# A change to a kernel

A Trainium2 kernel in raw Bass. Each change is traced through the code before it is run; then its result is given, and at the end why.

## The inputs

From the reference program:

~~~python
D_MODEL = 1024
BATCH = 1
SEQ = 256
DEPTH = 2
CHUNK = 64
Q_BLOCK = 128
P_DIM = 256
MLA_HEADS = 8
MLA_NOPE = 64
MLA_ROPE = 32
MLA_V = 64
Q_LORA = 256
KV_LORA = 256
ROPE_BASE = 10000.0
SB_HEADS = 8
SB_DIM = 64
FOX_HEADS = 16
FOX_DIM = 64
D_FF = ((-(-8 * D_MODEL // 3)) + 255) // 256 * 256
DEEPNORM_ALPHA = (2.0 * DEPTH) ** 0.25
DEEPNORM_BETA = (8.0 * DEPTH) ** -0.25
N_EVEN = (DEPTH + 1) // 2
N_ODD = DEPTH // 2
IN_A = Q_LORA + KV_LORA + MLA_ROPE
IN_B = 3 * SB_HEADS * SB_DIM
IN_C = 3 * FOX_HEADS * FOX_DIM + FOX_HEADS
MIX_A = MLA_HEADS * MLA_V + SB_HEADS * SB_DIM
MIX_C = FOX_HEADS * FOX_DIM
DEPTH_2 = 1
D_MIX = D_MODEL
RET_HEADS = 4
RET_DK = 128
RET_DV = 128
RET_CHUNK = 128
NSA_HEADS = 8
NSA_KV_GROUPS = 2
NSA_HPG = NSA_HEADS // NSA_KV_GROUPS
NSA_DH = 64
CMP_LEN = 32
CMP_STRIDE = 16
CMP_HID = 256
SEL_BLOCK = 64
SEL_TOPN = 16
WINDOW = 512
FORCED_SCORE = 1e9
ROPE_THETA = 10000.0
PEER_HEADS = 8
PEER_NKEYS = 128
PEER_TOPK = 16
PEER_DQ = 256
def setup_inputs(seed=0):
    out = dict(first_inputs(seed))
    for name, value in second_inputs(seed + 1).items():
        if name != "x":
            out[name + "_2"] = value
    return out
def setup_inputs(seed=0):
    import zlib
    import numpy as np
    out = dict(_drawn_inputs(seed))
    spreads = {}
    factors = {'a_q_norm': 8.0,
     'a_kv_norm': 8.0,
     'ple_b_gate': 8.0,
     'b_ada_2': 3.448,
     'g_norm_mix_2': 8.0,
     'pe_cmp_k_2': 8.0,
     'pe_cmp_v_2': 8.0,
     'w_cmp_k1_2': 3.569,
     'b_cmp_k1_2': 8.0,
     'w_cmp_k2_2': 3.546,
     'b_cmp_v1_2': 40.966,
     'g_norm_ffn_2': 7.647,
     'g_norm_final_2': 7.789}
    for name, (base, spread) in spreads.items():
        noise = np.random.default_rng([zlib.crc32(name.encode()), seed]).standard_normal(out[name].shape)
        drawn = base * np.exp(spread * noise) if base else spread * noise
        out[name] = __import__('jax').numpy.asarray(drawn.astype(out[name].dtype))
    for name, factor in factors.items():
        out[name] = (out[name] * factor).astype(out[name].dtype)
    return out
~~~

## The kernel

This version passes the check below. Parts that the changes do not touch are left out, as marked.

~~~python
from contextlib import ExitStack
import numpy as np
import concourse.bass as bass
from concourse import mybir
F32 = mybir.dt.float32
F32R = mybir.dt.float32r
U32 = mybir.dt.uint32
ALU = mybir.AluOpType
ACT = mybir.ActivationFunctionType
AX = mybir.AxisListType
ENG = mybir.EngineType
P = 128
S = 256
NT = S // P
D = 1024
KD = D // P
HALF = 512
F = 2816
KF = F // P
ALPHA = 4.0 ** 0.25
NH = 8
DH = 64
FOXH = 16
CHUNK = 64
NOPE, ROPE = 64, 32
QKD = NOPE + ROPE
RH, RDK = 4, 128
NCB = (S - 32) // 16 + 1
# ... lines 29 to 32 left out
LEAD = 32
# ... lines 34 to 37 left out
BIG = 1.0e30
TINY = float(np.finfo(np.float32).tiny)
KEEP = {}
# ... lines 41 to 57 left out
class Lane:
    def __init__(self, nc, engine, name):
        self.e, self.sem, self.n, self.seen = engine, nc.alloc_semaphore(f"{name}_done"), 0, {}
    def did(self, instruction):
        instruction.then_inc(self.sem, 1)
        self.n += 1
        return (self.sem, self.n)
    def wait(self, *results):
        for r in results:
            if r is None:
                continue
            sem, value = r
            if self.seen.get(id(sem), 0) < value:
                self.e.wait_ge(sem, value)
                self.seen[id(sem)] = value
def build(nc, a, out):
# ... lines 74 to 76 left out
    T, C, V, G = pe.e, act.e, dve.e, pool.e
    lanes = (pe, act, dve, pool)
    base = ExitStack()
    def barrier(who=lanes):
        for lane in who:
            lane.wait(*[(o.sem, o.n) for o in lanes if o.n], used_to_now())
    def release():
        barrier((act, dve, pool))
    def sb(stack, name, shape, dt=F32):
        return stack.enter_context(nc.sbuf_tensor(name, shape, dt))
    def load(engine, dst, src, name):
        sem = nc.alloc_semaphore(f"ld_{name}")
        engine.dma_start(dst, src).then_inc(sem, 16)
        return (sem, 16)
    bank = [base.enter_context(nc.psum_tensor(f"bank{i}", [P, HALF], F32))[:, :] for i in range(8)]
# ... lines 92 to 94 left out
    xh = sb(base, "xh", [P, KD, S], F32R)
    xl = sb(base, "xl", [P, KD, S], F32R)
# ... lines 97 to 99 left out
    mod = sb(base, "mod", [P, 6 * KD])
    gains = sb(base, "gains", [P, 2 * KD])
    nhalf = sb(base, "nhalf", [P, 4])
    ident = keep[:, slice(*KEEP["ident"])]
    iota = keep[:, slice(*KEEP["iota"])]
    ones = keep[:, slice(*KEEP["ones"])]
    def vcol(name, k=0, n=1):
        return vec[:, VEC[name][0] + k:VEC[name][0] + k + n]
# ... lines 108 to 113 left out
    def load_piece(slot, q):
        src = stream[bass.ds(q, 1)].rearrange("a p n -> (a p) n")
        sp.dma_start(ring[slot][:, :], src).then_inc(landed[slot], 16)
# ... lines 117 to 128 left out
    def split(q, i=None, low=V):
# ... lines 130 to 134 left out
        C.activation(wh[q % AHEAD][:, :], ring[slot][:, :], ACT.Copy).then_inc(s_high, 1)
        low.wait_ge(s_high, s + (q + 1))
        low.tensor_tensor(wl[q % AHEAD][:, :], ring[slot][:, :], wh[q % AHEAD][:, :],
                          ALU.subtract).then_inc(s_low, 1)
    def piece_ops(q, s, products):
        T.wait_ge(s_low, s + (q + 1))
        products(wh[q % AHEAD], wl[q % AHEAD]).then_inc(s_used, 1)
    def step(products, low=V):
        q = pos["q"]
        piece_ops(q, 0, products)
        if q + AHEAD < pieces:
            split(q + AHEAD, low=low)
        pos["q"] = q + 1
        ada_step()
        return (s_used, q + 1)
    def mm3(o, left, right, start, stop):
        T.matmul(o, left[0], right[0], start=start, stop=False, skip_group_check=True)
        T.matmul(o, left[0], right[1], start=False, stop=False, skip_group_check=True)
        return T.matmul(o, left[1], right[0], start=False, stop=stop, skip_group_check=True)
    operand = {"ready": []}
    def need_x(k):
        if operand["ready"]:
            pe.wait(operand["ready"][k // 2])
    def project(left, nk, dst, width=HALF, need=None):
        per = PIECE // width
        for k0 in range(0, nk, per):
            def products(h, l, k0=k0):
                for kk in range(min(per, nk - k0)):
                    k = k0 + kk
                    if left[0] is xh:
                        need_x(k)
                    if need:
                        need(k)
                    for t in range(NT):
                        ts = slice(t * P, (t + 1) * P)
                        last = mm3(dst[t], (left[0][:, k, ts], left[1][:, k, ts]),
                                   (h[:, kk * width:(kk + 1) * width], l[:, kk * width:(kk + 1) * width]),
                                   k == 0, k == nk - 1)
                return last
            done = step(products)
        return done
    def feature_piece(dst, low=V):
        def products(h, l):
            for k in range(KD):
                need_x(k)
                last = mm3(dst, (h[:, k * P:(k + 1) * P], l[:, k * P:(k + 1) * P]),
                           (xh[:, k, :], xl[:, k, :]), k == 0, k == KD - 1)
            return last
        return step(products, low)
    ada = {"next": None, "turn": 0, "every": 2}
    def ada_step():
# ... lines 186 to 189 left out
        if n < 6 * KD:
            act.wait(ada["done"][n - 2] if n >= 2 else None)
            C.dma_start(ada["tile"][n % 2][:, :], a["w_ada"][n]).then_inc(ada["sem"][n % 2], 16)
        if n >= 1:
            m = n - 1
            t = ada["tile"][m % 2]
            dve.wait((ada["sem"][m % 2], 16 * (m // 2 + 1)), ada["cond"])
            ada["done"].append(dve.did(V.tensor_tensor_reduce(
                out=t[:, :], in0=t[:, :], in1=ada["silu_c"][:, :], scale=1.0, scalar=0.0,
                op0=ALU.mult, op1=ALU.add, accum_out=mod[:, m:m + 1])))
        ada["next"] = n + 1
    def turn(src, dst_banks, ready):
        out = []
        for j in range(KD // 2):
            pe.wait(*ready[j])
# ... lines 205 to 211 left out
    def split_banks(banks, turned, gain=None, bias=None, tmp=None):
        operand["ready"] = []
        highs = []
        for j in range(len(banks) + 1):
            if j < len(banks):
                if gain is None:
                    act.wait(turned[j])
                    src = banks[j][:, :].rearrange("p (a t) -> p a t", a=2)
                else:
                    k = 2 * j
                    dve.wait(turned[j])
                    g = dve.did(V.tensor_scalar(tmp[:, k, :], banks[j][:, 0:S], gain(k), bias(k), ALU.mult, ALU.add))
                    act.wait(g)
                    g = act.did(C.activation(tmp[:, k + 1, :], banks[j][:, S:2 * S], ACT.Identity, bias=bias(k + 1),
                                             scale=gain(k + 1)))
                    act.wait(g)
                    src = tmp[:, k:k + 2, :]
                highs.append((act.did(C.activation(xh[:, 2 * j:2 * j + 2, :], src, ACT.Copy)), src))
            if j > 0:
                i = j - 1
                hi, src = highs[i]
                dve.wait(hi)
                operand["ready"].append(dve.did(V.tensor_tensor(xl[:, 2 * i:2 * i + 2, :], src, xh[:, 2 * i:2 * i + 2, :],
                                                                ALU.subtract)))
# ... lines 236 to 240 left out
    def name(s):
        uid[0] += 1
        return f"{s}_{uid[0]}"
    def residual_and_stats(z, st, g, y, scale, banks):
        dve.wait(y)
        gs = slice(g * HALF, (g + 1) * HALF)
        for t in range(NT):
            m = dve.did(V.scalar_tensor_tensor(z[:, t, gs], x[:, t, gs], scale, banks[t][:, :], ALU.mult, ALU.add))
        dve.wait(m)
        for t in range(NT):
            s = dve.did(V.bn_stats(st[:, t, g, :], z[:, t, gs]))
        return s
    def layer_norm_into_x(z, st, stats_done, g, b, rows, scope):
# ... lines 254 to 265 left out
        normed = []
# ... lines 267 to 271 left out
        turned = turn(z, bank[4:8], [normed] * 4)
        for t in range(NT):
            pool.wait(normed[t])
            m = pool.did(G.tensor_tensor(x[:, t, :], z[:, t, :], rows[0], ALU.mult))
            pool.wait(m)
            xd = pool.did(G.tensor_tensor(x[:, t, :], x[:, t, :], rows[1], ALU.add))
        lo = split_banks(bank[4:8], turned, lambda k: vcol(g, k), lambda k: vcol(b, k), tmp)
        return lo, xd
    def rope(dst, src, cos, sin, h, d, scope_tiles, ready, free=None):
# ... lines 281 to 287 left out
        dve.wait(*ready, free)
# ... lines 289 to 293 left out
    def values(o_banks, col, dv, w, v):
        T.matmul(o_banks[0][:, col:col + dv], w[:, 0:P], v[0], start=True, stop=True, skip_group_check=True)
        T.matmul(o_banks[1][:, col:col + dv], w[:, P:2 * P], v[0], start=True, stop=False, skip_group_check=True)
        return T.matmul(o_banks[1][:, col:col + dv], w[:, 2 * P:3 * P], v[1], start=False, stop=True,
                        skip_group_check=True)
    def head_region(b, h):
        return b[(h % 2) * DH:(h % 2 + 1) * DH, (h // 2 % 2) * S:(h // 2 % 2 + 1) * S]
    def values_T(o, w, v, first=True, last=True):
        T.matmul(o, v[0], w[:, 0:S], start=first, stop=False, skip_group_check=True)
        return T.matmul(o[:, P:S], v[1], w[:, S:384], start=False, stop=last, skip_group_check=True)
    def new_operand():
        operand["ready"] = [None] * (KD // 2)
    def deliver(j, b, done):
        src = b[:, :].rearrange("p (a t) -> p a t", a=2)
        act.wait(done)
        hi = act.did(C.activation(xh[:, 2 * j:2 * j + 2, :], src, ACT.Copy))
        dve.wait(hi)
        operand["ready"][j] = dve.did(V.tensor_tensor(xl[:, 2 * j:2 * j + 2, :], src, xh[:, 2 * j:2 * j + 2, :],
                                                      ALU.subtract))
    def softmax_heads(units, mask, scale, base, ready, opened_by=None):
        n = name("sm")
        scope = ExitStack()
        sc = [sb(scope, f"{n}_s{i}", [P, 384]) for i in range(3)]
        pr = [sb(scope, f"{n}_p{i}", [P, 384]) for i in range(4)]
        pt = [sb(scope, f"{n}_t{i}", [P, 384]) for i in range(2)]
        nm = sb(scope, f"{n}_m", [P, len(units), NT])
        sums = sb(scope, f"{n}_sum", [P, len(units), NT])
        rec = sb(scope, f"{n}_rec", [P, len(units), NT])
        masked, expd, normed, turned, moved, valued = {}, {}, {}, {}, {}, {}
        pe.wait(*ready)
        for st in range(len(units) + 4):
# ... lines 325 to 328 left out
            if u < len(units):
                _, q, k, v, extra, gate, _, _ = units[u]
                b = bank[u % 3]
                pe.wait(masked.get(u - 3))
                ex = extra is not None
# ... lines 334 to 339 left out
                scored = pe.did(last)
                dve.wait(scored, expd.get(u - 3))
                masked[u] = dve.did(V.scalar_tensor_tensor(sc[u % 3][:, :], b[:, 0:384], scale, mask,
                                                           ALU.mult, ALU.add))
                dve.wait(masked[u])
                V.tensor_reduce(nm[:, u, 0:1], sc[u % 3][:, 0:P], AX.X, ALU.max, negate=True)
                mx = dve.did(V.tensor_reduce(nm[:, u, 1:2], sc[u % 3][:, P:384], AX.X, ALU.max, negate=True))
                act.wait(mx, turned.get(u - 4))
                C.activation(pr[u % 4][:, 0:P], sc[u % 3][:, 0:P], ACT.Exp, bias=nm[:, u, 0:1],
                             accum_out=sums[:, u, 0:1])
                expd[u] = act.did(C.activation(pr[u % 4][:, P:384], sc[u % 3][:, P:384], ACT.Exp,
                                               bias=nm[:, u, 1:2], accum_out=sums[:, u, 1:2]))
            u = st - 1
            if 0 <= u < len(units):
                gate = units[u][5]
                dve.wait(expd[u])
# ... lines 356 to 361 left out
                pool.wait(m, expd[u])
                dve.wait(m)
                normed[u] = [
                    dve.did(V.tensor_scalar(pr[u % 4][:, 0:P], pr[u % 4][:, 0:P], rec[:, u, 0:1], None, ALU.mult)),
                    pool.did(G.tensor_scalar(pr[u % 4][:, P:384], pr[u % 4][:, P:384], rec[:, u, 1:2], None, ALU.mult))]
            u = st - 3
            if 0 <= u < len(units):
                b = bank[3 + u % 2]
                pe.wait(*normed[u], moved.get(u - 2))
                for c in range(3):
                    last = T.transpose(b[:, c * P:(c + 1) * P], pr[u % 4][:, c * P:(c + 1) * P], ident)
                turned[u] = pe.did(last)
                lane = dve if u % 2 else act
                lane.wait(turned[u], valued.get(u - 2))
                if u % 2:
                    moved[u] = dve.did(V.tensor_copy(pt[u % 2][:, :], b[:, 0:384]))
                else:
                    moved[u] = act.did(C.activation(pt[u % 2][:, :], b[:, 0:384], ACT.Copy))
            u = st - 4
            if 0 <= u < len(units):
                h, _, _, v, _, _, first, last_of_head = units[u]
                b = bank[5 + h // 4 % 2]
                pe.wait(moved[u])
                if h % 4 == 0 and first and h >= 8:
                    pe.wait(operand["ready"][base // 2 + h // 4 - 2])
                valued[u] = pe.did(values_T(head_region(b, h), pt[u % 2], v, first and not opened_by, last_of_head))
                if h % 4 == 3 and last_of_head:
# ... lines 389 to 394 stand in the diff
            b = banks[j % len(banks)]
            pe.wait(*ready, done.get(j - len(banks)))
            for kk in range(2):
                for t in range(NT):
                    s = src[2 * j + kk](t)
                    last = T.transpose(b[0:s.shape[1], kk * S + t * P:kk * S + (t + 1) * P], s, ident)
            tr = pe.did(last)
            rows = s.shape[1]
            act.wait(tr)
            done[j] = act.did(C.activation(dst[0:rows, 2 * j:2 * j + 2, :],
                                           b[0:rows, :].rearrange("p (a t) -> p a t", a=2), ACT.Copy,
                                           scale=scale))
        return done[len(src) // 2 - 1]
    early = ExitStack()
    con = sb(early, "con", [P, EARLY["_size"]])
    def cst(nm_, lo=0, n=None):
        b0, e0 = EARLY[nm_]
        return con[:, b0 + lo:(e0 if n is None else b0 + lo + n)]
    layers = ExitStack()
    rows = sb(layers, "rows", [P, 5, D])
    ada["tile"] = [sb(layers, f"ada{i}", [P, D]) for i in range(2)]
    ada["sem"] = [nc.alloc_semaphore(f"ada_landed{i}") for i in range(2)]
    ada["silu_c"] = sb(layers, "silu_c", [P, D])
    ada["done"] = []
# ... lines 419 to 421 left out
    for j in range(KD // 2):
        js = slice(2 * j, 2 * j + 2)
        act.wait(ld_xt[j])
        hi = act.did(C.activation(xh[:, js, :], xt_f[:, js, :], ACT.Copy))
        dve.wait(hi)
        operand["ready"].append(dve.did(V.tensor_tensor(xl[:, js, :], xt_f[:, js, :], xh[:, js, :], ALU.subtract)))
# ... lines 428 to 431 left out
    def load_behind(used, dst, src, nm_):
        G.wait_ge(s_used, used)
        return load(G, dst, src, nm_)
    ld_con = load_behind(1, con[:, :], a["early"], "early")
    ld_x = load_behind(3, x[:, :, :], a["x_tm"], "x_tm")
    later = {}
    def mixer_a():
        scope = ExitStack()
        sbv = sb(scope, "sb_v", [P, NT, HALF])
        va = sb(scope, "va", [P, NT, HALF])
        qT = sb(scope, "qa_T", [P, NH, S])
        kT = sb(scope, "ka_T", [P, NH, S])
        sqT = sb(scope, "sbq_T", [P, NH // 2, S])
        skT = sb(scope, "sbk_T", [P, NH // 2, S])
        heads_scope, scope = scope, ExitStack()
# ... lines 447 to 450 left out
        ss = sb(scope, "c_ss", [P, 2 * NT])
# ... lines 452 to 461 left out
        for lane in lanes:
            lane.wait(ld_keep, ld_con, ld_vec, half_set)
# ... lines 464 to 474 left out
        normed = []
# ... lines 476 to 482 left out
        for dst, b in ((sbq, bank[4:6]), (sbk, bank[6:8]), (sbv, bank[4:6])):
# ... lines 484 to 489 left out
            if dst is sbq:
                q_out = c
                turned = []
                for j in range(2):
                    pe.wait(*normed)
# ... lines 495 to 500 left out
                for k in range(4):
                    dve.wait(turned[k // 2])
# ... lines 503 to 507 left out
                lo = dve.did(V.tensor_tensor(cl[:, :, :], cT[:, :, :], ch[:, :, :], ALU.subtract))
# ... lines 509 to 514 left out
        for t in range(NT):
            rd, _ = rope(kr_t[:, t:t + 1, :], bank[3][:, t * ROPE:(t + 1) * ROPE].rearrange("p (h d) -> p h d", h=1),
# ... lines 517 to 527 left out
        for t in range(NT):
            rd, _ = rope(qa[:, t, :, NOPE:QKD], bank[4 + t][:, 0:256].rearrange("p (h d) -> p h d", h=NH),
# ... lines 530 to 540 left out
        barrier()
        q1 = pair_turn(qT, [lambda t, h=h: qa[:, t, h, :] for h in range(NH)], [], bank[0:2])
        k1 = pair_turn(kT, [lambda t, h=h: ka[:, t, h, :] for h in range(NH)], [], bank[2:4])
        q2 = pair_turn(sqT, [lambda t, m=m: sbq[:, t, m * P:(m + 1) * P] for m in range(4)], [], bank[4:6], DH ** -0.5)
        k2 = pair_turn(skT, [lambda t, m=m: sbk[:, t, m * P:(m + 1) * P] for m in range(4)], [], bank[6:8])
        barrier()
        scope.close()
        scope = ExitStack()
# ... lines 549 to 558 left out
        spz, cum, left, valued, ex, ln = {}, {}, {}, {}, {}, {}
        pe.wait((act.sem, act.n), (dve.sem, dve.n), (pool.sem, pool.n))
        for h in range(NH):
            b = bank[h]
            rs = slice((h % 2) * DH, (h % 2) * DH + DH)
            T.matmul(b[:, 0:S], skT[rs, h // 2, 0:P], sqT[rs, h // 2, :], start=True, stop=False,
                     skip_group_check=True)
# ... lines 566 to 568 left out
            ab = act.did(C.activation(az[:, h, :], b[:, 0:384], ACT.Abs))
            act.wait(ab)
            ex[h] = act.did(C.activation(lz[:, h, :], az[:, h, :], ACT.Exp, scale=-1.0))
        for h0 in range(0, NH, 2):
            act.wait(ex[h0 + 1])
            ln[h0] = ln[h0 + 1] = act.did(C.activation(lz[:, h0:h0 + 2, :], lz[:, h0:h0 + 2, :], ACT.Ln, bias=1.0))
        for st in range(NH + 1):
            h = st
            if h < NH:
                dve.wait(ln[h])
                s1 = dve.did(V.scalar_tensor_tensor(az[:, h, :], bank[h][:, 0:384], 0.0, lz[:, h, :], ALU.max, ALU.add))
                dve.wait(s1)
                spz[h] = dve.did(V.tensor_tensor(lz[:, h, :], az[:, h, :], cst("past_neg"), ALU.mult))
                b = bank[h]
                pe.wait(spz[h])
                T.matmul(b[:, 0:384], cst("suffix"), lz[:, h, :], start=False, stop=False, skip_group_check=True)
                cum[h] = pe.did(T.matmul(b[:, P:S], ones, lz[:, h, S:384], start=False, stop=True,
                                      skip_group_check=True))
            h = st - 1
            if h >= 0:
                dve.wait(cum[h])
                left[h] = dve.did(V.scalar_tensor_tensor(az[:, h, :], bank[h][:, 0:384], 0.0, cst("past_add"),
                                                         ALU.min, ALU.add))
                act.wait(left[h], valued.get(h - 2))
                used = act.did(C.activation(wz[h % 2][:, :], az[:, h, :], ACT.Exp))
                pe.wait(used)
                valued[h] = pe.did(values_T(head_region(bank[h // 4 * 4], h), wz[h % 2],
                                            [sbv[:, s, h * DH:(h + 1) * DH] for s in range(2)]))
                if h % 4 == 3:
                    deliver(2 + h // 4, bank[h // 4 * 4], valued[h])
# ... lines 599 to 655 stand in the diff
        sg = [sb(scope, f"silu{layer}_{i}", [P, S]) for i in range(3)]
        hf = [sb(scope, f"h_full{layer}_{i}", [P, S]) for i in range(3)]
        s_silu = nc.alloc_semaphore(f"silu_done{layer}")
        s_gate = nc.alloc_semaphore(f"gate_steps{layer}")
        q0 = pos["q"]
        def tile(u, i):
            n3 = 0 if i is None else i * 3
            s = 0 if i is None else i * BODY
            q = q0 + 2 * u
            ga, gb = bank[u % 3], bank[3 + u % 3]
            for piece, g in ((0, ga), (1, gb)):
                if piece == 0:
                    if i is not None or u >= 3:
                        T.wait_ge(s_gate, 3 * n3 + 3 * (u - 3) + 1 if i is not None else 3 * (u - 3) + 1)
                def products(h, l, g=g):
                    for k in range(KD):
                        if i is None:
                            need_x(k)
                        last = mm3(g[:, 0:S], (h[:, k * P:(k + 1) * P], l[:, k * P:(k + 1) * P]),
                                   (xh[:, k, :], xl[:, k, :]), k == 0, k == KD - 1)
                    return last
                piece_ops(q + piece, s, products)
# ... lines 678 to 696 left out
            V.tensor_tensor(lrow, hf[u % 3][:, :], hrow, ALU.subtract).then_inc(s_gate, 1)
# ... lines 698 to 705 left out
        sums = [bank[6], bank[7], bank[1], bank[4]]
        for g in range(2):
            y = project((hh, hl), KF, sums[2 * g:2 * g + 2],
                        need=lambda k: pe.wait((s_gate, 3 * max(k + 1, KF - 2))))
            done = residual_and_stats(z, st, g, y, ALPHA, sums[2 * g:2 * g + 2])
# ... lines 711 to 717 left out
    def ple(scope, layer, last_layer, loaded, x_done):
# ... lines 719 to 721 left out
        h = act.did(C.activation(phh[:, :, :], pf[:, :, :], ACT.Copy))
        dve.wait(h)
        p_ready = dve.did(V.tensor_tensor(pll[:, :, :], pf[:, :, :], phh[:, :, :], ALU.subtract))
        sig = {}
        for g in range(2):
            y = project((xh, xl), KD, bank[2 * g:2 * g + 2])
            gs = slice(g * HALF, (g + 1) * HALF)
            for t in range(NT):
                dve.wait(y)
                b = dve.did(V.tensor_tensor(u[:, t, gs], bank[2 * g + t][:, :], rows[:, 4, gs], ALU.add))
                act.wait(b)
                sig[t, g] = act.did(C.activation(u[:, t, gs], u[:, t, gs], ACT.Sigmoid))
        pe.wait(p_ready)
        done = []
        for g in range(2):
            y = project((phh, pll), 2, bank[4 + 2 * g:6 + 2 * g])
            gs = slice(g * HALF, (g + 1) * HALF)
            for t in range(NT):
                dve.wait(y, sig[t, g], x_done)
                m = dve.did(V.tensor_tensor(u[:, t, gs], u[:, t, gs], bank[4 + 2 * g + t][:, :], ALU.mult))
                lane = dve if g else pool
                lane.wait(m, x_done)
                done.append(lane.did(lane.e.tensor_tensor(x[:, t, gs], x[:, t, gs], u[:, t, gs], ALU.add)))
        if not last_layer:
            turned = turn(x, bank[0:4], [done[0:2], done[0:2], done[2:4], done[2:4]])
# ... lines 747 to 767 stand in the diff
        scope.close()
        ada["every"] = 2
        scope = ExitStack()
        z = sb(scope, f"z{layer}", [P, NT, D])
        st = sb(scope, f"stats{layer}", [P, NT, 2, 6])
        ple_operand = ple_load(scope, layer)
        sd = ffn(z, st, scope, layer, xd)
        lo, xd = layer_norm_into_x(z, st, sd, f"ln2_g{layer}", f"ln2_b{layer}", (rows[:, 2, :], rows[:, 3, :]), scope)
        if layer == 1:
# ... lines 777 to 782 stand in the diff
            gd = dve.did(V.scalar_tensor_tensor(gains[:, KD:2 * KD], mod[:, 4 * KD:5 * KD], 1.0, vcol("g_ffn", 0, KD),
                                                ALU.add, ALU.mult))
            dve.wait(gd)
        ada["every"] = 0
        done = ple(scope, layer, layer == 1, ple_operand, xd)
        release()
        scope.close()
    barrier()
    layers.close()
    def rms_operand(scope, which, x_done, banks):
        n = name("rms")
        sq = sb(scope, f"{n}_sq", [P, NT, D])
        ss = sb(scope, f"{n}_ss", [P, NT])
        sv = sb(scope, f"{n}_sv", [P, NT])
        rr = sb(scope, f"{n}_rr", [P, NT])
        tmp = sb(scope, f"{n}_tmp", [P, KD, S])
        act.wait(*x_done)
        s = act.did(C.activation(sq[:, 0, :], x[:, 0, :], ACT.Square, accum_out=ss[:, 0:1]))
        dve.wait(*x_done)
        s2 = dve.did(V.tensor_tensor_reduce(out=sq[:, 1, :], in0=x[:, 1, :], in1=x[:, 1, :], scale=1.0, scalar=0.0,
                                            op0=ALU.mult, op1=ALU.add, accum_out=ss[:, 1:2]))
        dve.wait(s, s2)
        e = dve.did(V.tensor_scalar(sv[:, :], ss[:, :], 1.0 / D, 1e-6, ALU.mult, ALU.add))
# ... lines 806 to 808 left out
        normed = [act.did(C.activation(sq[:, 0, :], x[:, 0, :], ACT.Copy, scale=rr[:, 0:1])),
                  dve.did(V.tensor_scalar(sq[:, 1, :], x[:, 1, :], rr[:, 1:2], None, ALU.mult))]
        turned = turn(sq, banks, [normed] * 4)
# ... lines 812 to 826 left out
    scope = ExitStack()
# ... lines 828 to 830 left out
    scope = ExitStack()
# ... lines 832 to 834 left out
    inner = ExitStack()
# ... lines 836 to 852 left out
    for n, (dst, kind) in enumerate(((rq, "r"), (rk, "r"), (rv, None), (rg, "silu"), (nq, "n"))):
        b = bank[2 * (n % 3):2 * (n % 3) + 2]
        pe.wait(freed.get(n - 3))
# ... lines 856 to 901 left out
    kT = {n: sb(inner, f"kT_{n}", [P, 2, S]) for n in kdup}
# ... lines 903 to 907 left out
        last = T.transpose(bank[7][:, t * 32:t * 32 + 3 * NH], gt_f[:, t * P:(t + 1) * P], ident[0:3 * NH, 0:3 * NH])
# ... lines 909 to 918 left out
    taken = {}
    def retention_values():
        for h in range(RH):
            pe.wait(taken[h])
            done = pe.did(values(bank[5:7], h * RDK, RDK, att[h], [rv[:, s_, h * RDK:(h + 1) * RDK] for s_ in range(2)]))
# ... lines 924 to 929 left out
        dve.wait(done)
# ... lines 931 to 1000 left out
    for n, bias in (("vc", "b_cmp_v"), ("kc", "b_cmp_k")):
        pe.wait(wins_done[n])
        hidden = bank[7 if n == "vc" else 0]
        for k0 in range(0, 16, 4):
            def products(h, l, k0=k0, n=n, hidden=hidden):
                for kk in range(4):
                    k = k0 + kk
                    cs = slice(kk * CMPH, (kk + 1) * CMPH)
                    last = mm3(hidden[0:2 * NCB, 0:CMPH], (whole[n][:, k, :, :].rearrange("p g c -> p (g c)"),
                                                            whole_l[n][:, k, :, :].rearrange("p g c -> p (g c)")),
                               (h[:, cs], l[:, cs]), k == 0, k == 15)
                return last
# ... lines 1013 to 1024 left out
        for m in range(2):
            src = bank[7][:, S + m * 32:S + m * 32 + 2 * NCB].rearrange("p (g c) -> p g c", g=2)
# ... lines 1027 to 1065 left out
    pe.wait(*operand["ready"][0:2], kcd, vcd)
# ... lines 1067 to 1118 left out
    units = []
# ... lines 1120 to 1127 left out
    for g in range(2):
        gs = slice(g * HALF, (g + 1) * HALF)
        y = project((xh, xl), KD, bank[2 * g:2 * g + 2])
        for t in range(NT):
# ... lines 1132 to 1134 left out
            xd = dve.did(V.tensor_tensor(x[:, t, gs], x[:, t, gs], mix[:, t, gs], ALU.add))
    release()
    scope.close()
    scope = ExitStack()
# ... lines 1139 to 1143 left out
    WA = sb(peer, "weighted", [P, NE, S])
# ... lines 1145 to 1168 left out
    moved, scored, copied = {}, {}, {}
    for st in range(2 * PH + 1):
        ph = st
        if ph < 2 * PH:
            b = bank[ph % 2]
            pe.wait(moved.get(ph - 2))
            if ph == 0:
                G.wait_ge(s_low, pos["q"] + AHEAD)
            y = feature_piece(b[:, 0:S], low=G)
            act.wait(y, scored.get(ph - 2))
# ... lines 1179 to 1182 left out
        pe.wait(moved[ph], ld_keys, copied.get(ph - 2))
# ... lines 1184 to 1187 left out
        scored[ph] = pe.did(last)
        act.wait(scored[ph], top.get(ph - 2))
        copied[ph] = act.did(C.activation(sc1[ph % 2], b2[:, 0:S].rearrange("p (t n) -> p t n", t=NT), ACT.Copy))
        dve.wait(copied[ph])
# ... lines 1192 to 1204 left out
    pe.wait(*copied.values())
    def down(q, s, u, n, first=False):
        if not first:
            T.wait_ge(s_gelu, n + (u - 2))
        def products(h, l):
            for k in range(KD):
                last = mm3(bank[4 + u % 3][:, 0:S], (h[:, k * P:(k + 1) * P], l[:, k * P:(k + 1) * P]),
                           (xh[:, k, :], xl[:, k, :]), k == 0, k == KD - 1)
            return last
# ... lines 1214 to 1219 left out
        row = WA[:, u, :] if i is None else WA[:, bass.ds(n + u, 1), :].rearrange("p a t -> p (a t)")
# ... lines 1221 to 1226 left out
    q1 = q0 + LEAD
# ... lines 1228 to 1285 left out
    def turn_route(n_, src, ready, dst):
        pe.wait(ready)
# ... lines 1288 to 1297 left out
    scope = ExitStack()
    TB = 4
# ... lines 1300 to 1312 left out
    def route_group(u, i):
# ... lines 1314 to 1320 left out
        if i is not None:
            G.wait_ge(s_wp, n + (u - GROUPS + 1))
# ... lines 1323 to 1330 left out
        else:
            v = r * (GROUPS - 1)
            G.tensor_tensor(o_j[:, :, :], iota_b, j_b, ALU.subtract).then_inc(s_dj, 1)
# ... lines 1334 to 1336 left out
            C.activation(o_j[:, :, :], o_j[:, :, :], ACT.Relu, scale=-1.0, bias=1.0).then_inc(s_aj, 1)
# ... lines 1338 to 1344 left out
        for k in range(TB):
            last = T.matmul(b[:, k * P:(k + 1) * P], o_i[:, k, :], o_j[:, k, :], start=True, stop=True,
                            skip_group_check=True)
        last.then_inc(s_wp, 1)
    def copy_group(u, i):
# ... lines 1350 to 1354 left out
        C.activation(WA[:, LEAD:NE, toks], by_tile[:, LEAD:NE, :], ACT.Copy).then_inc(s_wc, 1)
    def multiply_lead(u, i):
        n = 0 if i is None else i * GROUPS
        tok = TB * u if i is None else i * (GROUPS * TB) + TB * u
        dst = WA[:, 0:LEAD, slice(tok, tok + TB) if i is None else bass.ds(tok, TB)]
# ... lines 1360 to 1376 left out
    for lane in lanes:
        lane.wait((s_wc, S // TB), (s_wm, S // TB))
    scope.close()
    scope = ExitStack()
# ... lines 1381 to 1393 left out
    def weigh(q, s, u, n, first=False):
# ... lines 1395 to 1401 left out
    def parts(u, n, used, s):
# ... lines 1403 to 1406 left out
        V.tensor_tensor(wal[u % 3][:, :], tile_row(u, n), wah[u % 3][:, :], ALU.subtract).then_inc(s_parts, 1)
    def up(q, s, u, n):
        T.wait_ge(s_parts, n * 2 + (2 * u + 2))
        plain = isinstance(n, int)
        def products(h, l):
            for t in range(NT):
                ts = slice(t * P, (t + 1) * P)
                for g in range(2):
                    gs = slice(g * HALF, (g + 1) * HALF)
                    last = mm3(bank[2 * g + t][:, :], (wah[u % 3][:, ts], wal[u % 3][:, ts]), (h[:, gs], l[:, gs]),
                               plain and u == 0, plain and u == NE - 1)
            return last
# ... lines 1419 to 1424 left out
        weigh(q, s, u, n, first=i is None and u < 3)
# ... lines 1426 to 1429 left out
    V.wait_ge(s_low, q1 + AHEAD)
# ... lines 1431 to 1457 left out
    G.wait_ge(s_low, pieces - RING + 1)
# ... lines 1459 to 1461 left out
    barrier()
    y = WA[:, 0:8, :].rearrange("p j t -> p (j t)").rearrange("p (t d) -> p t d", t=NT)
    ss, sv, rr = WA[:, 8, 0:NT], WA[:, 9, 0:NT], WA[:, 10, 0:NT]
    grow = ring[g_slot]
    for t in range(NT):
        for g in range(2):
# ... lines 1468 to 1471 left out
            xd = dve.did(V.tensor_tensor(x[:, t, gs], x[:, t, gs], y[:, t, gs], ALU.add))
# ... lines 1473 to 1486 left out
def constants():
# ... lines 1488 to 1500 left out
    causal = np.where(t[None, :] <= t[:, None], 0.0, -BIG)
# ... lines 1502 to 1511 left out
    cn, sn = rope_table(DH)
    parts = {"causal": token_major(causal), "chunked": token_major(chunked),
             "past_neg": key_major(np.where(past, -1.0, 0.0)), "past_add": key_major(np.where(past, 0.0, -BIG)),
             "suffix": (idx[:, None] >= idx[None, :]), "cos_a": ca, "sin_a": sa, "cos_r": cr, "sin_r": sr,
             "cos_n": cn, "sin_n": sn, "decay": np.concatenate(decay, 1),
             "cmp_add": np.where(seen, 0.0, -BIG), "cmp_01": seen}
    early = np.concatenate([parts[n] for n in EARLY if n != "_size"], 1).astype(np.float32)
    keep = np.concatenate([np.eye(P), np.broadcast_to(idx[None, :], (P, P)), np.ones((P, P))], 1).astype(np.float32)
    return keep, early
def two_tiles(w):
    k, n = w.shape
    return w.reshape(k // 256, 2, P, n // HALF, HALF).transpose(3, 0, 2, 1, 4).reshape(-1, P, PIECE)
def four_tiles(w):
    return w.reshape(-1, 4, P, 256).transpose(0, 2, 1, 3).reshape(-1, P, PIECE)
def eight_tiles(w):
    w = np.pad(w, ((0, 0), (0, -w.shape[1] % P)))
# ... lines 1528 to 1533 stand in the diff
    uq = g["a_w_uq"][0].reshape(256, NH, QKD)
    ukv = g["a_w_ukv"][0].reshape(256, NH, 128)
    uq_rope = np.pad(uq[:, :, NOPE:].reshape(2, P, 256).transpose(1, 0, 2).reshape(1, P, HALF), ((0, 0), (0, 0), (0, HALF)))
    def ffn(l):
        return [between(eight_tiles(g["ffn_w1"][l]), eight_tiles(g["ffn_w3"][l])), two_tiles(g["ffn_w2"][l]),
                two_tiles(g["ple_w_gate"][l]), two_tiles(g["ple_w_proj"][l])]
    kv = w2_in[:, 2560:3328].reshape(D, 6, P)
    down = g["peer_down_2"][0].reshape(NE, NE, KD, P).transpose(1, 3, 2, 0).reshape(NE, P, PIECE)
    up = g["peer_up_2"][0].reshape(NE, NE, D).transpose(1, 0, 2)
    experts = np.concatenate([down[:LEAD], between(down[LEAD:], up[:NE - LEAD]), up[NE - LEAD:]])
    seq = [two_tiles(a_in[:, :512]), eight_tiles(a_in[:, 512:544]), two_tiles(a_in[:, 544:]),
# ... lines 1545 to 1551 stand in the diff
           eight_tiles(g["w_peer_q_2"][0]), experts]
    stream = np.concatenate(seq)
    def col(v):
        return v.reshape(-1, P).T
    def pe2(v):
        return v.reshape(16, 2, DH).transpose(1, 2, 0).reshape(P, 16)
    vec = {"qkv_norm": np.concatenate([col(g["a_q_norm"][0]), col(g["a_kv_norm"][0])], 1),
           "g_mix": col(g["g_norm_mix_2"][0]), "g_ffn": col(g["g_norm_ffn_2"][0]), "b_ada": col(g["b_ada_2"][0]),
           "b_f": np.pad(g["c_b_f"][0], (0, P - FOXH)).reshape(P, 1), "b_cmp_k": col(g["b_cmp_k1_2"][0]),
           "b_cmp_v": col(g["b_cmp_v1_2"][0]), "pe_k": pe2(g["pe_cmp_k_2"][0]), "pe_v": pe2(g["pe_cmp_v_2"][0])}
    for l in range(2):
        for n in ("ln1_g", "ln1_b", "ln2_g", "ln2_b"):
            vec[f"{n}{l}"] = col(g[n][l])
    keep, early = constants()
    x = g["x"][0]
    k2, v2 = g["w_cmp_k2_2"][0], g["w_cmp_v2_2"][0]
    cmp2 = np.concatenate([k2, k2, v2], 1).reshape(2, P, P + DH).transpose(1, 0, 2)
    return {
        "stream": stream, "keep": keep, "early": early,
        "vec": np.concatenate([vec[n] for n in VEC if n != "_size"], 1),
        "x_tm": x.reshape(NT, P, D).transpose(1, 0, 2), "x_fm": x.T.reshape(KD, P, S).transpose(1, 0, 2),
# ... lines 1573 to 1589 left out
~~~

## The check

Each version is built for the chip and then run in the instruction-level simulator with its race detector on. The run must end, and the outputs must be finite and agree with the reference within bounds. A version can fail by a data race, a semaphore race, a deadlock, NaN or inf, wrong values, a read of memory that it has not written, or a refusal by the build. The simulator fills memory that was never written with NaN and refuses most reads of bytes that still belong to an earlier tile.

## Change 1, to the kernel above

~~~diff
--- before.py
+++ after.py
@@ -389,6 +389,76 @@
                     deliver(base // 2 + h // 4, b, valued[u])
         release()
         scope.close()
+    def softmax_stream(units, mask, scale, scores, turns, outs, taken, give, masked, fill):
+        n = name("ss")
+        scope = ExitStack()
+        sc = [sb(scope, f"{n}_s{i}", [P, 384]) for i in range(2)]
+        pr = [sb(scope, f"{n}_p{i}", [P, 384]) for i in range(3)]
+        pt = [sb(scope, f"{n}_t{i}", [P, 384]) for i in range(2)]
+        nm = sb(scope, f"{n}_m", [P, len(units), NT])
+        sums = sb(scope, f"{n}_sum", [P, len(units), NT])
+        rec = sb(scope, f"{n}_rec", [P, len(units), NT])
+        expd, normed, turned, moved, valued = {}, {}, {}, {}, {}
+        for st in range(len(units) + 3):
+            u = st
+            if u < len(units):
+                _, q, k, v, gate, _, _, ready = units[u]
+                b = scores[u % 2]
+                pe.wait(masked.get(u - 2), *ready())
+                T.matmul(b[:, 0:P], q[:, 0:P], k[:, 0:P], start=True, stop=True, skip_group_check=True)
+                scored = pe.did(T.matmul(b[:, P:3 * P], q[:, P:2 * P], k, start=True, stop=True,
+                                         skip_group_check=True))
+                dve.wait(scored, expd.get(u - 2))
+                masked[u] = dve.did(V.scalar_tensor_tensor(sc[u % 2][:, :], b[:, 0:384], scale, mask,
+                                                           ALU.mult, ALU.add))
+                V.wait_ge(*masked[u])
+                V.tensor_reduce(nm[:, u, 0:1], sc[u % 2][:, 0:P], AX.X, ALU.max, negate=True)
+                mx = dve.did(V.tensor_reduce(nm[:, u, 1:2], sc[u % 2][:, P:384], AX.X, ALU.max, negate=True))
+                act.wait(mx, turned.get(u - 3))
+                C.activation(pr[u % 3][:, 0:P], sc[u % 2][:, 0:P], ACT.Exp, bias=nm[:, u, 0:1],
+                             accum_out=sums[:, u, 0:1])
+                expd[u] = act.did(C.activation(pr[u % 3][:, P:384], sc[u % 2][:, P:384], ACT.Exp,
+                                               bias=nm[:, u, 1:2], accum_out=sums[:, u, 1:2]))
+            u = st - 1
+            if 0 <= u < len(units):
+                gate = units[u][4]
+                V.wait_ge(*expd[u])
+                m = dve.did(V.tensor_scalar(rec[:, u, :], sums[:, u, :], TINY, None, ALU.max))
+                V.wait_ge(*m)
+                m = dve.did(V.reciprocal(rec[:, u, :], rec[:, u, :]))
+                if gate is not None:
+                    V.wait_ge(*m)
+                    m = dve.did(V.tensor_tensor(rec[:, u, :], rec[:, u, :], gate, ALU.mult))
+                pool.wait(m, expd[u])
+                V.wait_ge(*m)
+                normed[u] = [
+                    dve.did(V.tensor_scalar(pr[u % 3][:, 0:P], pr[u % 3][:, 0:P], rec[:, u, 0:1], None, ALU.mult)),
+                    pool.did(G.tensor_scalar(pr[u % 3][:, P:384], pr[u % 3][:, P:384], rec[:, u, 1:2], None, ALU.mult))]
+            u = st - 2
+            if 0 <= u < len(units):
+                b = turns[u % 2]
+                pe.wait(*normed[u], moved.get(u - 2))
+                for c in range(3):
+                    last = T.transpose(b[:, c * P:(c + 1) * P], pr[u % 3][:, c * P:(c + 1) * P], ident)
+                turned[u] = pe.did(last)
+                lane = dve if u % 2 else act
+                lane.wait(turned[u], valued.get(u - 2))
+                if u % 2:
+                    moved[u] = dve.did(V.tensor_copy(pt[u % 2][:, :], b[:, 0:384]))
+                else:
+                    moved[u] = act.did(C.activation(pt[u % 2][:, :], b[:, 0:384], ACT.Copy))
+            u = st - 3
+            if 0 <= u < len(units):
+                h, _, _, v, _, first, last_of_head, _ = units[u]
+                b = outs[h // 4 % 2]
+                T.wait_ge(*moved[u])
+                if h % 4 == 0 and first:
+                    pe.wait(taken.get(h // 4 - 2))
+                valued[u] = pe.did(values_T(head_region(b, h), pt[u % 2], v, first, last_of_head))
+                if h % 4 == 3 and last_of_head:
+                    taken[h // 4] = give(h // 4, b, valued[u])
+            fill(st)
+        return scope
     def pair_turn(dst, src, ready, banks, scale=1.0):
         done = {}
         for j in range(len(src) // 2):
@@ -599,57 +669,120 @@
         release()
         scope.close()
         heads_scope.close()
-    def mixer_c():
+    def mixer_c(z, st):
         scope = ExitStack()
-        qT = sb(scope, "foxq_T", [P, 8, S])
-        kT = sb(scope, "foxk_T", [P, 8, S])
-        qkv = [sb(scope, f"fox_{n}", [P, NT, D]) for n in "qkv"]
+        qT = sb(scope, "foxq_T", [P, FOXH, S])
+        kT = sb(scope, "foxk_T", [P, FOXH, S])
+        vv = sb(scope, "fox_v", [P, NT, D])
         fz = sb(scope, "fox_f", [FOXH, S])
         fa = sb(scope, "fox_a", [FOXH, S])
         fe = sb(scope, "fox_e", [FOXH, S])
         fone = sb(scope, "fox_one", [FOXH, S])
         fcum = sb(scope, "fox_cum", [FOXH, S])
-        f = feature_piece(bank[6][:, 0:S])
+        qone = pool.did(G.memset(qT[DH:DH + 1, :, :], 1.0))
+        f = feature_piece(bank[5][:, 0:S])
         V.memset(fone[:, :], 1.0)
-        dve.wait(f)
-        z = dve.did(V.tensor_scalar(fz[:, :], bank[6][0:FOXH, 0:S], vcol("b_f")[0:FOXH, :], None, ALU.add))
-        dve.wait(z)
-        act.wait(z)
+        V.wait_ge(*f)
+        zf = dve.did(V.tensor_scalar(fz[:, :], bank[5][0:FOXH, 0:S], vcol("b_f")[0:FOXH, :], None, ALU.add))
+        V.wait_ge(*zf)
+        C.wait_ge(*zf)
         ab = act.did(C.activation(fa[:, :], fz[:, :], ACT.Abs))
-        act.wait(ab)
+        C.wait_ge(*ab)
         ex = act.did(C.activation(fe[:, :], fa[:, :], ACT.Exp, scale=-1.0))
-        act.wait(ex)
+        C.wait_ge(*ex)
         ln = act.did(C.activation(fe[:, :], fe[:, :], ACT.Ln, bias=1.0))
-        dve.wait(ln)
+        V.wait_ge(*ln)
         lf = dve.did(V.scalar_tensor_tensor(fz[:, :], fz[:, :], 0.0, fe[:, :], ALU.min, ALU.subtract))
-        dve.wait(lf)
+        V.wait_ge(*lf)
         cu = dve.did(V.tensor_tensor_scan(fcum[:, :], fone[:, :], fz[:, :], 0.0, ALU.mult, ALU.add))
-        dve.wait(cu)
+        V.wait_ge(*cu)
         cum = dve.did(V.tensor_scalar(fcum[:, :], fcum[:, :], -float(DH ** 0.5), None, ALU.mult))
-        out = {}
-        n = 0
-        for i in range(3):
-            for g in range(2):
-                b = bank[2 * (n % 3):2 * (n % 3) + 2]
-                pe.wait(out.get(n - 3))
-                y = project((xh, xl), KD, b)
-                act.wait(y)
+        G.wait_ge(*cum)
+        ld_cum = load(G, kT[DH:DH + 1, :, :], fcum[:, :], "fox_cum")
+        copied = {}
+        mh = sb(scope, "fox_mix_h", [P, KD, S], F32R)
+        ml = sb(scope, "fox_mix_l", [P, KD, S], F32R)
+        mixed, masked, split_mix = {}, {}, {}
+        def two_k(dst, j, left, need):
+            def products(h, l):
+                for kk in range(2):
+                    k = 2 * j + kk
+                    need(k)
+                    for t in range(NT):
+                        ts = slice(t * P, (t + 1) * P)
+                        last = mm3(dst[t], (left[0][:, k, ts], left[1][:, k, ts]),
+                                   (h[:, kk * HALF:(kk + 1) * HALF], l[:, kk * HALF:(kk + 1) * HALF]),
+                                   k == 0, k == KD - 1)
+                return last
+            return step(products)
+        def give(j, b, done):
+            src = b[:, :].rearrange("p (a t) -> p a t", a=2)
+            C.wait_ge(*done)
+            hi = act.did(C.activation(mh[:, 2 * j:2 * j + 2, :], src, ACT.Copy))
+            V.wait_ge(*hi)
+            return dve.did(V.tensor_tensor(ml[:, 2 * j:2 * j + 2, :], src, mh[:, 2 * j:2 * j + 2, :], ALU.subtract))
+        def v_piece(g, j):
+            b = bank[6:8]
+            if j == 0:
+                pe.wait(copied.get("k"), copied.get("q"))
+            y = two_k(b, j, (xh, xl), need_x)
+            if j == KD // 2 - 1:
+                C.wait_ge(*y)
                 for t in range(NT):
-                    out[n] = act.did(C.activation(qkv[i][:, t, g * HALF:(g + 1) * HALF], b[t][:, :], ACT.Copy))
-                n += 1
-        barrier()
-        q1 = pair_turn(qT, [lambda t, m=m: qkv[0][:, t, m * P:(m + 1) * P] for m in range(8)], [], bank[0:4])
-        k1 = pair_turn(kT, [lambda t, m=m: qkv[1][:, t, m * P:(m + 1) * P] for m in range(8)], [], bank[4:8])
-        barrier()
-        def heads_of(tile):
-            return lambda h: tile[(h % 2) * DH:(h % 2 + 1) * DH, h // 2, :]
-        q, k = heads_of(qT), heads_of(kT)
-        ada["every"] = 1
-        new_operand()
-        softmax_heads([(h, q(h), k(h), [qkv[2][:, s, h * DH:(h + 1) * DH] for s in range(2)],
-                        (ident[0:FOXH, h:h + 1].broadcast_to([FOXH, P]), fcum[:, :]), None, True, True)
-                       for h in range(FOXH)], cst("causal"), DH ** -0.5, 0, [q1, k1, cum])
+                    copied["v", g] = act.did(C.activation(vv[:, t, g * HALF:(g + 1) * HALF], b[t][:, :], ACT.Copy))
+        def head_piece(kind, m):
+            b, dst = (bank[6], qT) if kind == "q" else (bank[7], kT)
+            pe.wait(copied.get(kind), copied.get(("v", 0)), copied.get(("v", 1)))
+            y = feature_piece(b[:, 0:S])
+            C.wait_ge(*y)
+            for odd in range(2):
+                copied[kind] = copied[kind, 2 * m + odd] = act.did(
+                    C.activation(dst[0:DH, 2 * m + odd, :], b[odd * DH:(odd + 1) * DH, 0:S], ACT.Copy))
+        def out_piece(g, j):
+            b = bank[6:8] if g == 0 else bank[0:2]
+            if j == 0 and g == 0:
+                pe.wait(copied["q"], copied["k"])
+            if j == 0 and g == 1:
+                pe.wait(masked[FOXH - 2], masked[FOXH - 1])
+            mixed[g] = two_k(b, j, (mh, ml), lambda k: pe.wait(split_mix[k // 2]))
+        for j in range(KD // 2):
+            v_piece(0, j)
+        for m in range(2):
+            head_piece("q", m)
+            head_piece("k", m)
+        def fill(st):
+            if st == 0:
+                head_piece("q", 2)
+                head_piece("k", 2)
+            elif st < 3:
+                head_piece("qk"[st - 1], 3)
+            elif st < 7:
+                v_piece(1, st - 3)
+                if st == 6:
+                    head_piece("q", 4)
+            elif st < 13:
+                if st == 7:
+                    head_piece("k", 4)
+                    head_piece("q", 5)
+                else:
+                    head_piece("kq"[st % 2], (st + 3) // 2)
+            elif st < 16:
+                out_piece(0, st - 13)
+            else:
+                out_piece(1, st - 16)
+        units = [(h, qT[0:DH + 1, h, :], kT[0:DH + 1, h, :], [vv[:, s, h * DH:(h + 1) * DH] for s in range(2)],
+                  None, True, True,
+                  lambda h=h: (copied["q", h], copied["k", h], qone, ld_cum)) for h in range(FOXH)]
+        inner = softmax_stream(units, cst("causal"), DH ** -0.5, bank[0:2], bank[2:4], bank[4:6], split_mix, give,
+                               masked, fill)
+        out_piece(0, 3)
+        residual_and_stats(z, st, 0, mixed[0], ALPHA, bank[6:8])
+        out_piece(1, 3)
+        sd = residual_and_stats(z, st, 1, mixed[1], ALPHA, bank[0:2])
+        release()
+        inner.close()
         scope.close()
+        return sd
     def ffn(z, st, scope, layer, before):
         hh = sb(scope, f"h_high{layer}", [P, KF, S], F32R)
         hl = sb(scope, f"h_low{layer}", [P, KF, S], F32R)
@@ -747,21 +880,24 @@
             done = [split_banks(bank[0:4], turned)]
         return done
     ada["next"] = None
-    for layer, mixer in ((0, mixer_a), (1, mixer_c)):
+    for layer in range(2):
         if layer == 1:
             pool.wait((dve.sem, dve.n))
             later["rows"] = load(G, rows[:, :, :], a["rows1"].unsqueeze(0).broadcast_to([P, 5, D]), "rows1")
         if layer == 1:
             ada["every"] = 2
         scope = ExitStack()
-        mixer()
-        ada["every"] = 0 if layer == 0 else 2
         z = sb(scope, f"z_mix{layer}", [P, NT, D])
         st = sb(scope, f"stats_mix{layer}", [P, NT, 2, 6])
-        dve.wait(ld_x)
-        for g in range(2):
-            y = project((xh, xl), KD, bank[2 * g:2 * g + 2])
-            sd = residual_and_stats(z, st, g, y, ALPHA, bank[2 * g:2 * g + 2])
+        if layer == 1:
+            sd = mixer_c(z, st)
+        else:
+            mixer_a()
+            ada["every"] = 0
+            dve.wait(ld_x)
+            for g in range(2):
+                y = project((xh, xl), KD, bank[2 * g:2 * g + 2])
+                sd = residual_and_stats(z, st, g, y, ALPHA, bank[2 * g:2 * g + 2])
         pool.wait(later["rows"])
         dve.wait(later["rows"])
         lo, xd = layer_norm_into_x(z, st, sd, f"ln1_g{layer}", f"ln1_b{layer}", (rows[:, 0, :], rows[:, 1, :]), scope)
@@ -777,6 +913,7 @@
             ada["every"] = 1
             while ada["next"] <= 6 * KD:
                 ada_step()
+            dve.wait(ada["done"][-1])
             mb = dve.did(V.tensor_tensor(mod[:, :], mod[:, :], vcol("b_ada", 0, 6 * KD), ALU.add))
             dve.wait(mb)
             V.scalar_tensor_tensor(gains[:, 0:KD], mod[:, KD:2 * KD], 1.0, vcol("g_mix", 0, KD), ALU.add, ALU.mult)
@@ -1528,6 +1665,12 @@
     return w.reshape(KD, P, -1, P).transpose(2, 1, 0, 3).reshape(-1, P, PIECE)
 def between(a, b):
     return np.stack([a, b], 1).reshape(-1, P, PIECE)
+def fox(w, w_out):
+    def heads(m):
+        return [eight_tiles(w[:, D * i + m * P:D * i + (m + 1) * P]) for i in range(2)]
+    v = [two_tiles(w[:, 2 * D + g * HALF:2 * D + (g + 1) * HALF]) for g in range(2)]
+    return [eight_tiles(w[:, 3 * D:]), v[0], *heads(0), *heads(1), *heads(2), *heads(3), v[1],
+            *heads(4), *heads(5), *heads(6), *heads(7), w_out[[0, 1, 2, 4, 5, 6, 3, 7]]]
 def layouts(i):
     g = {k: np.asarray(v) for k, v in i.items()}
     a_in, c_in, w2_in = g["a_w_in"][0], g["c_w_in"][0], g["w_in_2"][0]
@@ -1545,7 +1688,7 @@
            two_tiles(uq[:, :, :NOPE].reshape(256, 512)), uq_rope,
            two_tiles(ukv[:, :, :NOPE].reshape(256, 512)), two_tiles(ukv[:, :, NOPE:].reshape(256, 512)),
            two_tiles(g["a_w_out"][0]), *ffn(0),
-           eight_tiles(c_in[:, 3072:]), two_tiles(c_in[:, :3072]), two_tiles(g["c_w_out"][0]), *ffn(1),
+           *fox(c_in, two_tiles(g["c_w_out"][0])), *ffn(1),
            two_tiles(w2_in[:, :2560]), two_tiles(kv[:, [0, 2, 1, 3]].reshape(D, 512)),
            four_tiles(kv[:, [4, 5]].reshape(D, 256)), eight_tiles(w2_in[:, 3328:]),
            four_tiles(g["w_cmp_v1_2"][0]), four_tiles(g["w_cmp_k1_2"][0]), two_tiles(g["w_out_2"][0]),
~~~

### Trace

1. The diff, hunk by hunk.
- `softmax_stream`: new. It touches sc ×2, pr ×3, pt ×2, nm, sums, rec; `scores`, `turns` and `outs` bank pairs; dicts `taken` and `masked`; callbacks `give` and `fill`.
- `mixer_c(z, st)`: qT/kT become [P,16,S] with row 64 as an extra contraction row. New vv, mh, ml. Banks 0:2 scores, 2:4 turns, 4:6 outs, 6:8 projections; the forget gate moves from bank 6 to bank 5. One new DMA `ld_cum`. The output projection and residual move inside.
- Layer loop: z and st are allocated before the mixer; layer 1 takes `sd` from `mixer_c`.
- `dve.wait(ada["done"][-1])` is added before `mb`.
- `fox` and the stream list: weight pieces reordered.

2. Stream order against consumption. `fox` gives f, v0 ×4, q0 k0 q1 k1 q2 k2 q3 k3, v1 ×4, q4 k4 … q7 k7, then w_out 0,1,2,4,5,6,3,7. The count is 1+4+8+4+8+8 = 33; before it was 1+24+8 = 33, so later piece numbers hold. Code order: f, `v_piece(0,0..3)`, q0 k0 q1 k1. fill(0) takes q2 k2, fill(1) q3, fill(2) k3, fill(3..6) v1 and then q4 at 6, fill(7) k4 q5. For st 8..12, `"kq"[st % 2], (st + 3) // 2` gives k5, q6, k6, q7, k7. fill(13..15) are out(0,0..2), fill(16..18) out(1,0..2), then out(0,3), out(1,3). `two_tiles` numbers w_out as 4g+j, so 0,1,2,4,5,6,3,7 is exactly that order. Each head piece is 128 columns through `eight_tiles`, one piece [P,1024]. They agree.

3. Is any `ready()` lookup early? Unit h is scored at st=h, before fill(h). Heads 0–3 precede the loop; 4,5 come from fill(0); 6,7 from fill(1),(2); 8,9 from fill(6),(7); 10,11 from 7,8; 12,13 from 9,10; 14,15 from 11,12. Every key exists before its use, and `pe.wait` covers `copied["q", h]`, `copied["k", h]`, `qone` and `ld_cum`. The tuple unpacking has eight fields in both places, and `units[u][4]` is the gate.

4. Contraction over rows 0:65. `copied` writes rows 0:64 of qT and kT; `G.memset(qT[DH:DH + 1, :, :], 1.0)` writes row 64 of qT for all 16 heads, and the DMA writes row 64 of kT from fcum. G waits `cum` before issuing, and PE waits the full 16. No row above 64 is read. Value: 1·(−8·cum_k)·(1/8) = −cum_k, the term the old selector matmul added. ACT copies PSUM partitions 64:128 to SBUF 0:64; starts at 0 and 64 are quadrant starts, and the Trainium skill states no refusal of that.

5. Is `load(G, kT[DH:DH + 1, :, :], fcum[:, :], ...)` legal? Destination is [1,16,256] on one partition, source [16,256] over 16 partitions. Both hold 4096 elements, dim 0 is the partition on each side, and no later dim steps partitions, so the DMA rule of the Trainium skill's DMA page is respected. Whether the builder demands equal ranks is not printed; some doubt remains.

6. Banks 6 and 7. `v_piece(0,0)` has no previous copied entry. The earlier readers were ple of layer 0: its g=1 multiplies on DVE precede `done[2:4]`, which `turn` waits on PE. Later: `head_piece` waits the same-kind copy and both v entries; `v_piece(1,0)` waits k and q; `out_piece(0,0)` waits copied q and k. ACT copies t=0 then t=1, and the kept entry is the later one on a FIFO engine. At st 6, q4 waits `("v",1)` before touching bank 6. Closed.

7. Banks 0, 1 and 2, 3. Layer-0 `split_banks` read banks 0–3; f's `need_x(0..7)` makes PE wait all four subtracts first. Scores wait `masked.get(u - 2)`, the only reader. `out_piece(1,0)` at st 16 waits masked[14], masked[15], both set by st 15. Turns wait `moved.get(u - 2)`.

8. Banks 4 and 5. f's reader `zf` precedes cum and ld_cum, which PE waits before unit 0, so head 4's write to bank 5 is safe. At h=8 `taken.get(0)` is the DVE subtract, itself after the ACT copy; h=12 takes entry 1. Heads 0 and 2 share quadrants of one bank, and each head's start clears bits; the groups run one after another, so no open sum is lost, only bits of a finished one.

9. Ring buffers. sc[u%2] waits expd(u−2). pr[u%3] waits turned(u−3), issued at st u−1, one trip earlier. pt[u%2] waits valued(u−2), issued at st u+1 while the copy is at u+2. First trips take None and skip. At u=15, pr[0] waits turned[12], issued at st 14. The DVE chain sums, max, reciprocal, scale has `V.wait_ge(*m)` at each same-engine dependency; the VectorE page's warning on same-engine read-after-write is met. Pool waits m and expd.

10. vv: heads 0–7 read columns 0:512, whose copy PE waited on in q0. Heads 8 and up are valued from st 11; PE waited `("v",1)` at st 6.

11. mh/ml: `split_mix[j]` is set at st 4j+6, that is 6, 10, 14, 18. Out pieces j=0,1,2 run at 13, 14, 15 and j=3 after the loop. Each `need` finds its key and waits. Accumulation starts at k==0 and stops at k==7; between pieces nothing else writes that bank, so `has_written` survives.

12. Could the queues hang? Each wait of the new `mixer_c` and `softmax_stream` names an increment emitted earlier in program order, including split_mix and step's own pieces, so no cycle arises from the printed lines of these two. `split` internals are left out but unchanged.

13. Residual: DVE waits mixed[0] (s_used) and reads 6:8 while PE writes banks 0 and 1: different banks. `release()` includes `used_to_now()`, so the PE reads of mh/ml through s_used precede reuse. Closing order is inner, then scope, both inside z: last in, first out. `layer_norm_into_x` turns into banks 4:8 only after normed, which follows the DVE reads.

14. ada: layer 1 now runs at every=2, so fewer steps finish early. The `while` loop completes them, and the added wait orders `mod` before `mb`. `done` is non-empty by then.

15. Space: mixer_c holds about 32+8+5+16+10.5 KiB plus z's 8, about 80; with `layers` near 40 it stays below the 128 KiB that WA alone takes later over the same base. In layer 0 z adds 8 KiB under mixer_a; its full sum is not printed, but its visible heads are 32 KiB.

16. Weighing: no ordering, indexing or lifetime fault was met. The riskiest new access is the row-64 DMA into kT, ordered by `G.wait_ge(*cum)` and by `ld_cum` in `ready()`; its unequal ranks are the residual build risk. The forecast is a pass.

Verdict before the run: it passes the check (chance of passing: 80 in 100).

### Result

The version passed the check.

## Why change 1 passed

A near version failed with a data race:

~~~text
RaceCondition: Single-core race (core 0)
READ(mod) without proper synchronization with prior op WRITE(mod) which is DVE instruction #749, but this READ is only synchronized with DVE instructions through #748.
Prior Instruction I-5566 : DVE TENSOR_TENSOR_REDUCE wait:S[ada_landed0]>=384 out=[dt.float32@ada0_set:[[1024, 128], [1, 1024]], dt.float32@mod_set+46:[[48, 128], [1, 1]]] in=[dt.float32@ada0_set:[[1024, 128], [1, 1024]], dt.float32@silu_c_set:[[1024, 128], [1, 1024]], 0, 1] isa_opcode=174 verify=True op_name=TENSOR_TENSOR_REDUCE rd1_en=True subdim=0 shape=CustomDveShape.TTSS imm2=0.0 row=1 perf_max=0 stateful=False 
[cut]
~~~

From that version to this one:

~~~diff
--- before.py
+++ after.py
@@ -914,4 +914,5 @@
             while ada["next"] <= 6 * KD:
                 ada_step()
+            dve.wait(ada["done"][-1])
             mb = dve.did(V.tensor_tensor(mod[:, :], mod[:, :], vcol("b_ada", 0, 6 * KD), ALU.add))
             dve.wait(mb)
~~~

The easiest place to break was the read of `mod` by `mb`, right behind the last adaLN reductions. The loop `while ada["next"] <= 6 * KD` ends at n = 48, so the last two `tensor_tensor_reduce` write columns 46 and 47. `ada_step` issues them on DVE, and DVE waits there only for the tile's DMA and `ada["cond"]`, not for the reductions themselves.

The near version differs by one line. Its message names a write of `mod_set+46` with `wait:S[ada_landed0]>=384`; 16 * (46 // 2 + 1) = 384, so m = 46. The read was ordered through #748 only. Likely that order came through the tile for n = 47: its DMA waits for `ada["done"][45]`, and reduction 47 waits for that DMA.

`dve.wait(ada["done"][-1])` waits for reduction 47's count. Only DVE increments that semaphore, by 1 each, so the count also requires reduction 46. The rule comes from the message and from the VectorE page: its DRAIN does not make a same-engine read-after-write safe.

The kernel before the change lacked this line. There `mixer_c` set `ada["every"] = 1`; likely the reductions finished earlier, with DVE waits behind them. `ada_step`'s first lines are left out.

The trace in hindsight. The forecast was right. Step 14 decided it: it saw that at `every=2` fewer steps finish early and that the added wait orders `mod` before `mb`. It did not show that the last count also covers column 46, and step 16 ranked the row-64 DMA as riskier.

Step 15's sum leaves out `con`, which `cst("causal")` still uses and whose size is not printed, so its space argument was a guess. Step 12 rested on the left-out body of `split`.

The pass settles for this build the doubts on the unequal DMA ranks in step 5, the partition-shifting copies in step 4 and the space in step 15. It does not settle them for the chip (not run).

To carry over. When a change slows or moves a stepwise producer so that its last steps run directly before their consumer on VectorE, check that the consumer waits for the last step's own completion count, since queue order does not order the read.
